# A change to a kernel

A Trainium2 kernel in Tile. Each change is traced through the code before it is run; then its result is given, and at the end why.

## The inputs

From the reference program:

~~~python
D_MODEL = 1024
BATCH = 1
SEQ = 512
DEPTH = 1
ATTN_HEADS = 8
ATTN_KV_HEADS = 2
ATTN_GROUP = ATTN_HEADS // ATTN_KV_HEADS
ATTN_HEAD_DIM = 64
ATTN_WIDTH = ATTN_HEADS * ATTN_HEAD_DIM
KV_WIDTH = ATTN_KV_HEADS * ATTN_HEAD_DIM
WINDOW = 128
ATTN_BLOCK = 128
HGRN_HEADS = 4
HGRN_DK = 128
HGRN_DV = 128
HGRN_WIDTH = HGRN_HEADS * HGRN_DK
HGRN_V_WIDTH = HGRN_HEADS * HGRN_DV
HGRN_CHUNK = 32
N_BRANCHES = 2
IN_WIDTH = ATTN_WIDTH + 2 * KV_WIDTH + 2 * HGRN_WIDTH + 2 * HGRN_V_WIDTH + N_BRANCHES * D_MODEL
PEER_HEADS = 8
PEER_N_KEYS = 128
PEER_N_EXPERTS = PEER_N_KEYS * PEER_N_KEYS
PEER_KEY_DIM = 128
PEER_TOPK = 16
PEER_TOKEN_BLOCK = 128
EPS = 1e-6
MASK_VALUE = -1e30
kernel_name = "hybrid_swa_hgrn2_peer_gated_block"
_drawn_inputs = setup_inputs
def setup_inputs(seed: int = 0) -> dict:
    key = jax.random.key(seed)
    ks = jax.random.split(key, 16)
    f32 = jnp.float32
    n = jax.random.normal
    return {
        "x": n(ks[0], (BATCH, SEQ, D_MODEL), f32),
        "norm_mix_g": 1.0 + 0.02 * n(ks[1], (DEPTH, D_MODEL), f32),
        "w_in": n(ks[2], (DEPTH, D_MODEL, IN_WIDTH), f32) * D_MODEL ** -0.5,
        "attn_sinks": n(ks[3], (DEPTH, ATTN_HEADS), f32),
        "hgrn_lb_logits": 0.1 * n(ks[4], (DEPTH + 1, HGRN_WIDTH), f32),
        "hgrn_norm_g": 1.0 + 0.02 * n(ks[5], (DEPTH, HGRN_DV), f32),
        "w_attn_proj": n(ks[6], (DEPTH, ATTN_WIDTH, D_MODEL), f32) * ATTN_WIDTH ** -0.5,
        "w_hgrn_proj": n(ks[7], (DEPTH, HGRN_V_WIDTH, D_MODEL), f32) * HGRN_V_WIDTH ** -0.5,
        "w_out": n(ks[8], (DEPTH, D_MODEL, D_MODEL), f32) * D_MODEL ** -0.5,
        "norm_ffn_g": 1.0 + 0.02 * n(ks[9], (DEPTH, D_MODEL), f32),
        "w_peer_q": n(ks[10], (DEPTH, D_MODEL, PEER_HEADS * 2 * PEER_KEY_DIM), f32) * D_MODEL ** -0.5,
        "peer_keys": n(ks[11], (DEPTH, 2, PEER_HEADS, PEER_N_KEYS, PEER_KEY_DIM), f32) * PEER_KEY_DIM ** -0.5,
        "peer_u": n(ks[12], (DEPTH, PEER_N_EXPERTS, D_MODEL), f32) * D_MODEL ** -0.5,
        "peer_v": n(ks[13], (DEPTH, PEER_N_EXPERTS, D_MODEL), f32) * PEER_HEADS ** -0.5,
        "norm_final_g": 1.0 + 0.02 * n(ks[14], (D_MODEL,), f32),
    }
def setup_inputs(seed=0):
    import zlib
    import numpy as np
    out = dict(_drawn_inputs(seed))
    spreads = {}
    factors = {'hgrn_lb_logits': 4.489, 'hgrn_norm_g': 3.296, 'norm_final_g': 8.269, 'norm_ffn_g': 3.128}
    for name, (base, spread) in spreads.items():
        noise = np.random.default_rng([zlib.crc32(name.encode()), seed]).standard_normal(out[name].shape)
        drawn = base * np.exp(spread * noise) if base else spread * noise
        out[name] = __import__('jax').numpy.asarray(drawn.astype(out[name].dtype))
    for name, factor in factors.items():
        out[name] = (out[name] * factor).astype(out[name].dtype)
    return out
~~~

## The kernel

This version passes the check below. Parts that the changes do not touch are left out, as marked.

~~~python
import numpy as np
import concourse.bass as bass
from concourse import mybir
from concourse.act_sets import SETS
F32 = mybir.dt.float32
F32R = mybir.dt.float32r
F16 = mybir.dt.float16
I32 = mybir.dt.int32
U32 = mybir.dt.uint32
AF = mybir.ActivationFunctionType
OP = mybir.AluOpType
AX = mybir.AxisListType
PSUM = bass.MemoryType.PSUM
DRAM = bass.MemoryType.DRAM
P = 128
D = 1024
KD = D // P
S = 512
NB = S // P
AH, AKV, AG, HD = 8, 2, 4, 64
HH = 4
CH = 32
PH, TK = 8, 16
NE = 128
X = 32
XR = P // X
XG = P // XR
T0 = P + X
DT = S - T0
DB = NB - 1
EPS = 1e-6
EXP_LN_SET = [s.name for s in SETS].index("natural_log_exp_and_others")
RND = 1.5 * 2.0 ** 23
EQB = 1
GS = 4096.0
GC = 4
TG = 16
QT = 4
OT = 8
LOOK = 26
LATE = 17
S4 = 3
HB = 2
VPRE = 2
GLAG = 3
GB = 4
TAILC = 2
HELD = 5
LASTU = 2
EARLY = 16
UEND = 116
TL = 2
F1 = 1.5
def host(inp):
    g = {k: np.asarray(v) for k, v in inp.items()}
    A = np.ascontiguousarray
    w = g["w_in"][0]
    o = np.cumsum([0, 512, 128, 128, 512, 512, 512, 512, 1024, 1024])
    aq, ak, av, hq, hf, hi, hg, ga, gh = [w[:, o[i]:o[i + 1]] for i in range(9)]
    aq = aq.reshape(D, AKV, AG, HD).transpose(0, 2, 1, 3).reshape(D, 512)
    def fm(m):
        return m.reshape(KD, P, m.shape[1] // P, P).transpose(2, 1, 0, 3)
    def tm(m):
        return m.reshape(KD // 2, 2, P, m.shape[1]).transpose(0, 2, 1, 3)
    wa = g["w_attn_proj"][0].reshape(AKV, AG, HD, D).transpose(1, 0, 2, 3).reshape(AG, P, KD, P)
    wh = g["w_hgrn_proj"][0].reshape(HH, P, KD, P)
    wo = g["w_out"][0]
    u = g["peer_u"][0]
    v = g["peer_v"][0]
    i = np.arange(P)
    same = (i[:, None] // CH) == (i[None, :] // CH)
    tri = (same & (i[:, None] <= i[None, :])).astype(np.float32)
    later = (same & (i[:, None] > i[None, :])).astype(np.float32)
    dist = (i[:, None] + P) - np.arange(2 * P)[None, :]
    ok = (dist >= 0) & (dist < P)
    dist = np.where(ok, dist, 1e36).astype(np.float32)
    const = np.concatenate(
        [np.eye(P, dtype=np.float32), tri, later, dist,
         np.full((P, P), 1.0 / P, np.float32),
         np.broadcast_to(np.repeat(np.arange(TK, dtype=np.float32), NB), (P, TK * NB)),
         np.broadcast_to(np.repeat(np.arange(P, dtype=np.float32), QT), (P, P * QT)),
         (i[:, None] % X == i[None, :X]).astype(np.float32)], 1)
    return {
        "x": A(g["x"][0]),
        "xt": A(g["x"][0].T.reshape(KD, P, S)),
        "gmix": A(g["norm_mix_g"][0].reshape(KD, P).T),
        "gffn": A(g["norm_ffn_g"]),
        "gfin": A(g["norm_final_g"].reshape(1, D)),
        "lb": A(g["hgrn_lb_logits"].reshape(1, 2, 512)),
        "sinks": A(g["attn_sinks"]),
        "ghg": A(g["hgrn_norm_g"].reshape(P, 1)),
        "wfm": A(np.concatenate([fm(hq), fm(aq), fm(ak), fm(av), fm(hg),
                                 np.stack([fm(ga), fm(gh)], 1).reshape(16, P, KD, P)])),
        "wtm": A(np.stack([tm(hf), tm(hi)])),
        "wmg": A(np.concatenate([wa, wh]).transpose(2, 1, 0, 3)),
        "wout": A(np.stack([tm(wo[:, :512]), tm(wo[:, 512:])])),
        "wq": A(fm(g["w_peer_q"][0])),
        "keys": A(g["peer_keys"][0].transpose(1, 0, 3, 2).reshape(2 * PH, P, NE)),
# ... lines 99 to 104 left out
def layer(nc, tc, a, out, probe=None, upto=99):
    probe = probe or (lambda *x: None)
    V, ACT, PE, POOL, SP = nc.vector, nc.scalar, nc.tensor, nc.gpsimd, nc.sync
    from contextlib import ExitStack
    es = ExitStack()
    oc = es.enter_context(tc.tile_pool(name="oc", bufs=1))
    cur = {}
    dr = es.enter_context(tc.tile_pool(name="dr", bufs=1, space=DRAM))
    uid = [0]
    def nm(s):
        uid[0] += 1
        return f"{s}_{uid[0]}"
    def bank(shape=(P, 512), tag="m"):
        pool, bufs = cur["ps"]
        return pool.tile(list(shape), F32, tag=tag, bufs=bufs[tag], name=nm("b"))
    def s4(shape, dt=F32):
        return oc.tile(list(shape), dt, tag="s4", bufs=S4, name=nm("s4"))
    def e8(shape, dt=F32):
        return oc.tile(list(shape), dt, tag="e8", bufs=3, name=nm("e8"))
    def hi_of(dst, src):
        ACT.activation(dst, src, AF.Copy)
    def lo_of(dst, src, hi):
        V.tensor_tensor(dst, src, hi.bitcast(F32), op=OP.subtract)
    def wload(src, shape, parts=1, eng=None):
        raw = s4(shape)
        n = shape[1] // parts
        for i in range(parts):
            m = slice(i * n, (i + 1) * n)
            cur["dma"] = SP.dma_start(raw[:, m], src[:, m])
        return wsplit(raw, shape, parts, eng)
    def wsplit(raw, shape, parts=1, eng=None):
        hi = oc.tile(list(shape), F32R, tag="hi", bufs=HB, name=nm("hi"))
        lo = oc.tile(list(shape), F32R, tag="lo", bufs=HB, name=nm("lo"))
        n = shape[1] // parts
        for i in range(parts):
            m = slice(i * n, (i + 1) * n)
            hi_of(hi[:, m], raw[:, m])
            (eng or V).tensor_tensor(lo[:, m], raw[:, m], hi[:, m].bitcast(F32), op=OP.subtract)
        return hi, lo
    ident = oc.tile([P, P], F32, name="ident")
    ghg = oc.tile([P, 1], F32, name="ghg")
    h20 = oc.tile([P, D], F32, name="h20")
    epst = oc.tile([P, 1], F32, name="epst")
    V.memset(epst, EPS)
    def rstd_of(src, scr, n=D):
        ss = oc.tile([P, 1], F32, tag="ss", bufs=8, name=nm("ss"))
        ACT.activation(scr, src, AF.Square, accum_out=ss)
        r = oc.tile([P, 1], F32, tag="ss", bufs=8, name=nm("rs"))
        ACT.activation(r, ss, AF.Ln, bias=epst, scale=1.0 / n)
        ACT.activation(r, r, AF.Exp, scale=-0.5)
        return r
    def exp_ln_set():
        i = mybir.InstLoadActFuncSet(name=nc.get_next_instruction_name(), ins=[], outs=[], act_func_set_id=EXP_LN_SET)
        return tc.keep_in_program_order(ACT.add_instruction(i)).ins
    def big(shape, dt):
        return oc.tile(list(shape), dt, tag="hT", bufs=2, name=nm("hT"))
    NPT = DT // TG
    zX = dr.tile([X, D], F32, name="zX")
    Gd = dr.tile([NE // GC, P, NPT, GC * TG], F32, name="Gd")
    with tc.tile_pool(name="front", bufs=1) as fr, tc.tile_pool(name="psf", bufs=1, space=PSUM) as psf:
        cur["ps"] = psf, {"p": 4, "m": 4}
        def s2(shape=(P, 512), dt=F32):
            return fr.tile(list(shape), dt, tag="s2", bufs=22, name=nm("s2"))
        def t2(shape=(P, 512), dt=F32):
            return fr.tile(list(shape), dt, tag="t2", bufs=11, name=nm("t2"))
        def gt(shape=(P, 512), dt=F32):
            return fr.tile(list(shape), dt, tag="g", bufs=20, name=nm("g"))
        gm = fr.tile([P, KD], F32, name="gm")
        ones = fr.tile([P, P], F32, name="ones")
        tri = fr.tile([P, P], F32, name="tri")
        later = fr.tile([P, P], F32, name="later")
        dist = fr.tile([P, 2 * P], F32, name="dist")
        sink = fr.tile([P, AH], F32, name="sink")
        hh_, hl_ = big([P, KD, S], F32R), big([P, KD, S], F32R)
        sumsq = fr.tile([P, S], F32, name="sumsq")
# ... lines 180 to 192 left out
        rs = fr.tile([P, S], F32, name="rs")
        rc = fr.tile([P, NB], F32, name="rc")
        def rms():
            rb = bank()
            PE.matmul(rb, ones, sumsq, start=True, stop=True)
            cb = bank((P, NB))
            for n in range(NB):
                PE.matmul(cb[:, n:n + 1], sumsq[:, n * P:(n + 1) * P], ones[:, 0:1], start=True, stop=True)
            for r, b in ((rc, cb), (rs, rb)):
                ACT.activation(r, b, AF.Ln, bias=epst, scale=P / D)
                ACT.activation(r, r, AF.Exp, scale=-0.5)
        def proj_tm(j):
            bs = [bank(tag="p") for _ in range(NB)]
            for kk in range(KD // 2):
                if j == 0:
                    tokens(2 * kk)
                wh, wl = wload(a["wtm"][j, kk], [P, 2, 512], 2 if j == 0 and kk == 0 else 1)
                if j == 0:
                    tokens(2 * kk + 1)
                if j == 0 and kk == 3:
                    with tc.issue_after(ld):
                        rms()
                for k2 in range(2):
                    k = 2 * kk + k2
                    for n in range(NB):
                        t = slice(n * P, (n + 1) * P)
                        PE.matmul(bs[n], hh_[:, k, t], wh[:, k2, :], start=k == 0, stop=False)
                        PE.matmul(bs[n], hl_[:, k, t], wh[:, k2, :], start=False, stop=False)
                        PE.matmul(bs[n], hh_[:, k, t], wl[:, k2, :], start=False, stop=k == KD - 1)
            return bs
        def mm3(b, wh, wl, rh, rl, ks, start, stop):
            for i, k in enumerate(ks):
                PE.matmul(b, wh[:, k, :], rh(i), start=start and i == 0, stop=False)
                PE.matmul(b, wh[:, k, :], rl(i), start=False, stop=False)
            for i, k in enumerate(ks):
                PE.matmul(b, wl[:, k, :], rh(i), start=False, stop=stop and i == len(ks) - 1)
        def proj_fm(ct):
            wh, wl = wload(a["wfm"][ct], [P, KD, P])
            b = bank(tag="p")
            mm3(b, wh, wl, lambda i: hh_[:, i, :], lambda i: hl_[:, i, :], range(KD), True, True)
            return b
        ktm, logf = [], []
        POOL.dma_start(gm, a["gmix"])
        POOL.dma_start(ones, a["const"][:, 5 * P:6 * P])
        ld = exp_ln_set()
        fb = proj_tm(0)
        lg = t2()
        lg1 = t2()
        ACT.dma_start(lg, a["lb"][:, 0, :].to_broadcast([P, 512]))
        ACT.dma_start(lg1, a["lb"][:, 1, :].to_broadcast([P, 512]))
        ACT.dma_start(ident, a["const"][:, 0:P])
        ACT.dma_start(tri, a["const"][:, P:2 * P])
        ACT.dma_start(later, a["const"][:, 2 * P:3 * P])
        ACT.dma_start(dist, a["const"][:, 3 * P:5 * P])
        ACT.dma_start(sink, a["sinks"].to_broadcast([P, AH]))
        ACT.dma_start(ghg, a["ghg"])
        trim = fr.tile([P, P], I32, name="trim")
        V.tensor_copy(trim, tri)
        mx = t2()
        V.tensor_tensor(mx, lg, lg1, op=OP.max)
        V.tensor_tensor(lg, lg, mx, op=OP.subtract)
        V.tensor_tensor(lg1, lg1, mx, op=OP.subtract)
# ... lines 255 to 257 left out
        V.tensor_tensor(lg1, lg, lg1, op=OP.add)
        V.reciprocal(mx, lg1)
        lb = gt()
        V.tensor_tensor(lb, lg, mx, op=OP.mult)
# ... lines 262 to 299 left out
        for i in range(2):
            z = fr.tile([P, HH, P], F32, name=f"am{i}")
# ... lines 302 to 306 left out
        for n in range(NB):
# ... lines 308 to 354 left out
            so = fr.tile([P, HH], F32, tag="sm", bufs=12, name=nm("so"))
# ... lines 356 to 373 left out
        V.tensor_tensor(kf, proj_fm(8), rs, op=OP.mult)
        vf = t2()
        V.tensor_tensor(vf, proj_fm(9), rs, op=OP.mult)
# ... lines 377 to 383 left out
        for n in range(NB):
            K = P if n == 0 else 2 * P
            k0 = 0 if n == 0 else (n - 1) * P
            hpb = 512 // K
            mx = fr.tile([P, AH], F32, tag="sm", bufs=12, name=nm("mx"))
# ... lines 389 to 402 left out
            sk = fr.tile([P, AH], F32, tag="sm", bufs=12, name=nm("sk"))
# ... lines 404 to 407 left out
            sm = fr.tile([P, AH], F32, tag="sm", bufs=12, name=nm("sm"))
# ... lines 409 to 448 left out
        oh, ol = [], []
# ... lines 450 to 496 left out
        xs_ = dr.tile([NB, P, D], F32, name="x2s")
        ld = exp_ln_set()
        gb = []
        for hf in range(2):
            gb.append(gt())
            SP.dma_start(gb[hf], a["gffn"][:, hf * 512:(hf + 1) * 512].to_broadcast([P, 512]))
        def norm2(n):
            s2_ = oc.tile([P, 2], F32, tag="s2_", bufs=4, name=nm("s2_"))
# ... lines 505 to 509 left out
            r = oc.tile([P, 1], F32, tag="ss", bufs=8, name=nm("rs"))
# ... lines 511 to 519 left out
        def turn(n, h2):
            t = slice(n * P, (n + 1) * P)
            for hf in range(2):
                b = bank((P, 4, P))
                for k in range(4):
                    PE.transpose(b[:, k, :], h2[hf][:, k * P:(k + 1) * P], ident)
                hi_of(zh[:, 4 * hf:4 * hf + 4, t], b)
                lo_of(zl[:, 4 * hf:4 * hf + 4, t], b, zh[:, 4 * hf:4 * hf + 4, t])
# ... lines 528 to 562 left out
    with tc.tile_pool(name="peer", bufs=1) as pp, tc.tile_pool(name="psp", bufs=1, space=PSUM) as psp, ExitStack() as ps:
# ... lines 564 to 566 left out
        KEEP = LOOK + LATE + E8S
        extra = [e8([P, 5, DT]) for _ in range(2)]
        extra = [t[:, i] for t in extra for i in range(5)]
        def gel_tile(c):
            i = c % KEEP
            if i < LOOK:
                return pp.tile([P, DT], F32, tag="gel", bufs=LOOK, name=nm("gel"))
            if i < LOOK + LATE:
                return cur["gel2"].tile([P, DT], F32, tag="gel2", bufs=LATE, name=nm("gel"))
            return extra[i - LOOK - LATE]
# ... lines 577 to 592 left out
        def act_chunk(c):
            for _ in act_pieces(c):
                pass
        todo = iter(range(NE))
        nu = [0]
        def fill(n):
            for _ in range(n):
                c = next(todo, None)
                if c is not None:
                    act_chunk(c)
                    nu[0] += 1
        work = []
        def piece(limit):
            while len(work) < 2 and nu[0] < limit:
                work.append(act_pieces(next(todo), True))
                next(work[-1])
                nu[0] += 1
            if work and next(work[0], 0) == 0:
                work.pop(0)
        gta = pp.tile([P, NB, PH * TK], F32, name="gta")
        i12 = pp.tile([P, 2, NB, PH * TK], F32, name="i12")
        iok = pp.tile([P, P, QT], F16, name="iok")
        axt = e8([P, 2, D])
        class Sparse:
            def __init__(self, n, w):
                self.n, self.w = n, w
                self.idx = pp.tile([P, w], I32, name=f"idx{n}")
                self.gate = gta[:, 0, :] if n == 0 else pp.tile([P, w], F32, name=f"gate{n}")
                self.act = pp.tile([P, w], F32, name=f"act{n}")
                self.wt = pp.tile([P, w], F32, name=f"wt{n}")
                self.ax = axt[:, n, :]
        sp0, sp1 = Sparse(0, PH * TK), Sparse(1, XG)
        idxt = pp.tile([P, PH * TK], I32, name="idxt")
        steps = [(sp0, "un", j) for j in range(sp0.w)] + [(sp1, "un", j) for j in range(sp1.w)] \
            + [(sp1, "v", j) for j in range(sp1.w)] + [(sp0, "v", j) for j in range(sp0.w)]
        NS = len(steps)
        gq = []
        def gather(i):
            b, src, j = steps[i]
            t = cur["ga"].tile([P, D], F32, tag="ga", bufs=GB, name=nm("ga"))
            tc.keep_in_program_order(POOL.indirect_dma_start(
                out=t, out_offset=None, in_=a[src], in_offset=bass.IndirectOffsetOnAxis(ap=b.idx[:, j:j + 1], axis=0)))
            gq.append(t)
        def sparse(i):
            t = gq.pop(0)
            b, src, j = steps[i]
            if src == "un":
                V.scalar_tensor_tensor(t, t, 1.0, h20, op0=OP.mult, op1=OP.mult, accum_out=b.act[:, j:j + 1])
                if j == b.w - 1:
                    ACT.activation(b.act, b.act, AF.Gelu)
                    V.tensor_tensor(b.wt, b.act, b.gate, op=OP.mult)
                    if b is sp0:
                        for r in range(XR):
                            POOL.dma_start(h20[r * X:(r + 1) * X, :], zX)
            elif j == 0:
                V.tensor_scalar(b.ax, t, b.wt[:, j:j + 1], None, op0=OP.mult)
            else:
                V.scalar_tensor_tensor(b.ax, t, b.wt[:, j:j + 1], b.ax, op0=OP.mult, op1=OP.add)
        nga, nsp = [0], [0]
        def pace(goal, after):
            while nga[0] < min(goal, NS):
                gather(nga[0])
                nga[0] += 1
                if nga[0] > GLAG:
                    with tc.issue_after(after):
                        sparse(nsp[0])
                    nsp[0] += 1
        with tc.tile_pool(name="win", bufs=1) as wp:
            iota = wp.tile([P, TK, NB], F16, name="iota")
            io32 = wp.tile([P, TK, NB], F32, name="io32")
            SP.dma_start(io32, a["const"][:, 6 * P:6 * P + TK * NB].rearrange("p (a n) -> p a n", n=NB))
            V.tensor_copy(iota, io32)
            iok32 = wp.tile([P, P, QT], F32, name="iok32")
            SP.dma_start(iok32, a["const"][:, 6 * P + TK * NB:6 * P + TK * NB + P * QT].rearrange("p (i t) -> p i t", t=QT))
            V.tensor_copy(iok, iok32)
            def w16(shape, dt, tag, bufs=2):
                return wp.tile(list(shape), dt, tag=tag, bufs=bufs, name=nm(tag))
            NK = (P, NB, TK)
            def route(h, tv, ti):
                hs = slice(h * TK, (h + 1) * TK)
                v1, v2 = tv[:, 0], tv[:, 1]
                cand = w16((P, NB, 64), F32, "cand")
                V.tensor_tensor(cand[:, :, 0:16], v1[:, :, 0:1].to_broadcast([P, NB, 16]), v2, op=OP.add)
                V.tensor_tensor(cand[:, :, 16:40].rearrange("p h (a b) -> p h a b", a=3),
                                v1[:, :, 1:4].unsqueeze(3).to_broadcast([P, NB, 3, 8]),
                                v2[:, :, 0:8].unsqueeze(2).to_broadcast([P, NB, 3, 8]), op=OP.add)
                V.tensor_tensor(cand[:, :, 40:56].rearrange("p h (a b) -> p h a b", a=4),
                                v1[:, :, 4:8].unsqueeze(3).to_broadcast([P, NB, 4, 4]),
                                v2[:, :, 0:4].unsqueeze(2).to_broadcast([P, NB, 4, 4]), op=OP.add)
                V.tensor_tensor(cand[:, :, 56:64], v1[:, :, 8:16],
                                v2[:, :, 0:1].to_broadcast([P, NB, 8]), op=OP.add)
                best = w16(NK, F32, "best")
                pos = w16(NK, U32, "pos")
                for n in range(NB):
                    c2 = w16((P, 64), F32, "c2")
                    V.max(best[:, n, 0:8], cand[:, n, :])
                    V.max_index(pos[:, n, 0:8], best[:, n, 0:8], cand[:, n, :])
                    V.match_replace(out=c2, in_to_replace=best[:, n, 0:8], in_values=cand[:, n, :],
                                    imm_value=-3.0e38)
                    V.max(best[:, n, 8:16], c2)
                    V.max_index(pos[:, n, 8:16], best[:, n, 8:16], c2)
                gate = gta[:, :, hs]
                ge = w16(NK, F32, "ge")
                nb_ = w16((P, NB), F32, "nb")
                V.tensor_scalar(nb_, best[:, :, 0], -1.0, None, op0=OP.mult)
                sm = w16((P, NB), F32, "gsm")
                for n in range(NB):
                    ACT.activation(ge[:, n], best[:, n], AF.Exp, bias=nb_[:, n:n + 1], accum_out=sm[:, n:n + 1])
                V.reciprocal(sm, sm)
                for n in range(NB):
                    ACT.activation(gate[:, n], ge[:, n], AF.Copy, scale=sm[:, n:n + 1])
                k16 = w16((P, 2, TK, NB), F16, "k16")
                for w in range(2):
                    ACT.activation(k16[:, w].rearrange("p a n -> p n a"), ti[:, w], AF.Copy)
                pf = w16(NK, F32, "pf")
                ACT.activation(pf, pos, AF.Copy)
                x8 = w16(NK, F32, "x8")
                ACT.activation(x8, pos, AF.Copy, scale=0.125, bias=-0.4375)
                x4 = w16(NK, F32, "x4")
                ACT.activation(x4, pos, AF.Copy, scale=0.25, bias=-0.375)
                yield
                af = w16(NK, F32, "af")
                tf = w16(NK, F32, "tf")
                V.tensor_scalar(tf, pf, RND - 48.0, RND, op0=OP.add, op1=OP.max)
                V.scalar_tensor_tensor(tf, x8, RND - 1.0, tf, op0=OP.add, op1=OP.max)
                V.scalar_tensor_tensor(tf, x4, RND - 6.0, tf, op0=OP.add, op1=OP.max)
                ACT.activation(af, tf, AF.Copy, bias=-RND)
                st = w16(NK, F32, "st")
                V.tensor_scalar(st, af, 8.0, 8.0, op0=OP.mult, op1=OP.add)
                V.scalar_tensor_tensor(st, af, 16.0, st, op0=OP.mult, op1=OP.min)
                V.tensor_scalar(tf, af, 4.0, 24.0, op0=OP.mult, op1=OP.add)
                V.tensor_tensor(st, st, tf, op=OP.min)
                V.scalar_tensor_tensor(st, af, 48.0, st, op0=OP.add, op1=OP.min)
                r16 = w16((P, 2, TK, NB), F16, "r16")
                ACT.activation(r16[:, 0].rearrange("p k n -> p n k"), af, AF.Copy)
                V.tensor_tensor(r16[:, 1].rearrange("p k n -> p n k"), pf, st, op=OP.subtract)
                shape = [P, 2 * TK, TK, NB]
                eq = w16(shape, F16, "eq", EQB)
                V.tensor_tensor(eq, iota.unsqueeze(1).to_broadcast(shape),
                                r16.rearrange("p w k n -> p (w k) n").unsqueeze(2).to_broadcast(shape),
                                op=OP.is_equal)
                e4 = eq.rearrange("p (w k) a n -> p w k (a n)", w=2)
                V.tensor_tensor(e4, e4, k16.rearrange("p w a n -> p w (a n)").unsqueeze(2)
                                .to_broadcast([P, 2, TK, TK * NB]), op=OP.mult)
                for m_ in (8, 4, 2):
                    V.tensor_tensor(eq[:, :, 0:m_, :], eq[:, :, 0:m_, :], eq[:, :, m_:2 * m_, :], op=OP.add)
                V.tensor_tensor(i12[:, :, :, hs].rearrange("p w n k -> p w k n"),
                                eq[:, :, 0, :].rearrange("p (w k) n -> p w k n", w=2),
                                eq[:, :, 1, :].rearrange("p (w k) n -> p w k n", w=2), op=OP.add)
            tv = ti = None
            routing = iter(())
            for hp in range(2 * PH):
                h, p_ = divmod(hp, 2)
                if p_ == 0:
                    tv = w16((P, 2, NB, TK), F32, "tv", 3)
                    ti = w16((P, 2, NB, TK), U32, "ti", 3)
                ky = wp.tile([P, NE], F32, tag="ky", bufs=3, name=nm("ky"))
                SP.dma_start(ky, a["keys"][hp])
                if hp == 0:
                    q = q0
                else:
                    wh, wl = wload(a["wq"][hp], [P, KD, P])
                    b = bank()
                    mm3(b, wh, wl, lambda k: zh[:, k, :], lambda k: zl[:, k, :], range(KD), True, True)
                    q = wp.tile([P, S], F32, tag="qp", bufs=2, name=nm("qp"))
                    ACT.activation(q, b, AF.Copy)
                sb = bank((P, NB, NE))
                for n in range(NB):
                    PE.matmul(sb[:, n, :], q[:, n * P:(n + 1) * P], ky, start=True, stop=True)
                fill(int(F1 * (hp + 1)) - int(F1 * hp))
                next(routing, None)
                for n in range(NB):
                    sc = sb[:, n, :]
                    v_, i_ = tv[:, p_, n, :], ti[:, p_, n, :]
                    m = wp.tile([P, NE], F32, tag="mr", bufs=4, name=nm("mr"))
                    V.max(v_[:, 0:8], sc)
                    V.max_index(i_[:, 0:8], v_[:, 0:8], sc)
                    V.match_replace(out=m, in_to_replace=v_[:, 0:8], in_values=sc, imm_value=-3.0e38)
                    V.max(v_[:, 8:16], m)
                    V.max_index(i_[:, 8:16], v_[:, 8:16], m)
                if p_ == 1:
                    routing = route(h, tv, ti)
            for _ in routing:
                pass
            for n, dst in ((0, sp0.idx), (1, idxt)):
                e = w16((P, PH * TK), F32, "e")
                V.scalar_tensor_tensor(e, i12[:, 0, n, :], float(NE), i12[:, 1, n, :], op0=OP.mult, op1=OP.add)
                ACT.activation(dst, e, AF.Copy)
            for r in range(XR):
                p_, c_ = slice(r * X, (r + 1) * X), slice(r * XG, (r + 1) * XG)
                SP.dma_start(sp1.idx[p_, :], idxt[0:X, c_])
                SP.dma_start(sp1.gate[p_, :], gta[0:X, 1, c_])
        cur["ga"] = ps.enter_context(tc.tile_pool(name="gap", bufs=1, reuse_waits="tile"))
        cur["gel2"] = ps.enter_context(tc.tile_pool(name="gel2", bufs=1, reuse_waits="tile"))
        with tc.tile_pool(name="gb", bufs=1, reuse_waits="tile") as gp:
            iT = gp.tile([P, 2, DT], F16, name="iT")
            gs = gp.tile([P, DT], F32, name="gs")
            g16 = gp.tile([P, 2, DT], F16, name="g16")
            fill(2)
            for n in range(1, NB):
                f = X if n == 1 else 0
                t = slice((n - 1) * P - X + f, n * P - X)
                b = bank((P, 4, P))
                for w in range(2):
                    PE.transpose(b[:, w, :], i12[:, w, n, :], ident)
                PE.transpose(b[:, 2, :], gta[:, n, :], ident)
                ACT.activation(iT[:, :, t], b[:, 0:2, f:], AF.Copy)
                ACT.activation(gs[:, t], b[:, 2, f:], AF.Copy, scale=GS)
                V.tensor_copy(g16[:, 0, t], gs[:, t])
                V.tensor_tensor(g16[:, 1, t], gs[:, t], g16[:, 0, t], op=OP.subtract)
            NQ = OT // QT
            shape = [P, NQ, P, QT]
            for s_ in range(NPT):
                G_ = gp.tile([P, NE, TG], F32, tag="G", bufs=2, name=nm("G"))
                for o in range(TG // OT):
                    t = slice(s_ * TG + o * OT, s_ * TG + (o + 1) * OT)
                    def row(x):
                        return x.rearrange("p (q t) -> p q t", t=QT).unsqueeze(2).to_broadcast(shape)
                    ioq = iok.unsqueeze(1).to_broadcast(shape)
                    oh = gp.tile([P, 3, NQ, P, QT], F16, tag="oh", bufs=2, name=nm("oh"))
                    V.tensor_tensor(oh[:, 0], ioq, row(iT[:, 0, t]), op=OP.is_equal)
                    V.tensor_tensor(oh[:, 2], ioq, row(iT[:, 1, t]), op=OP.is_equal)
                    V.tensor_tensor(oh[:, 1], oh[:, 2], row(g16[:, 0, t]), op=OP.mult)
                    last = V.tensor_tensor(oh[:, 2], oh[:, 2], row(g16[:, 1, t]), op=OP.mult)
                    for q in range(NQ):
                        b = bank((P, QT, P))
                        for i in range(QT):
                            for w in range(2):
                                lastg = tc.keep_in_program_order(PE.matmul(b[:, i, :], oh[:, 0, q, :, i], oh[:, 1 + w, q, :, i], start=w == 0, stop=w == 1))
                        m = o * OT + q * QT
                        ACT.activation(G_[:, :, m:m + QT].rearrange("p c t -> p t c"), b, AF.Copy)
                        piece(KEEP - HELD)
                ACT.dma_start(Gd.rearrange("g p s f -> s p g f")[s_], G_.rearrange("p (g c) t -> p g (c t)", c=GC))
                pace((s_ + 1) // 3, last.ins)
        late = ps.enter_context(tc.tile_pool(name="late", bufs=1, reuse_waits="tile"))
        cur["late"] = late
        acc = [[bank() for _ in range(2)] for _ in range(DB)]
        fold = late.tile([P, X], F32, name="fold")
        SP.dma_start(fold, a["const"][:, 6 * P + TK * NB + P * QT:])
        vraw = {}
        def v_load(c):
            if c < NE:
                vraw[c] = late.tile([P, D], F32, tag="vr", bufs=2, name=nm("vr"))
                SP.dma_start(vraw[c], a["vc"][c])
        gts = {}
        def g_load(g):
            if g < NE // GC:
                gts[g] = late.tile([P, NPT, GC * TG], F32, tag="gt", bufs=2, name=nm("gt"))
                return SP.dma_start(gts[g], Gd[g])
        with tc.issue_after(lastg.ins):
            fill(KEEP - nu[0] - LASTU)
        for c in range(VPRE):
            v_load(c)
        g0 = g_load(0)
        pace(EARLY, last.ins)
        with tc.issue_after(lastg.ins), tc.issue_after(g0.ins):
            fill(LASTU)
        def scale_of(ss, n):
            r = oc.tile([P, 1], F32, tag="ss", bufs=8, name=nm("rs"))
            with tc.issue_after(ld):
                ACT.activation(r[0:n, :], ss, AF.Ln, bias=epst[0:n, :], scale=1.0 / D)
                ACT.activation(r[0:n, :], r[0:n, :], AF.Exp, scale=-0.5)
            return r[0:n, :]
        def final_rows(y, add, t, n):
            s2_ = oc.tile([P, 2], F32, tag="s2_", bufs=4, name=nm("s2_"))
            sq = s4([P, D])
            for hf in range(2):
                d = slice(hf * 512, (hf + 1) * 512)
                V.tensor_tensor(y[:, d], y[:, d], add[hf], op=OP.add)
                ACT.activation(sq[0:n, d], y[:, d], AF.Square, accum_out=s2_[0:n, hf:hf + 1])
            ss = oc.tile([P, 1], F32, tag="ss", bufs=8, name=nm("rs"))
            V.tensor_tensor(ss[0:n, :], s2_[0:n, 0:1], s2_[0:n, 1:2], op=OP.add)
            r = scale_of(ss[0:n, :], n)
            for hf in range(2):
                d = slice(hf * 512, (hf + 1) * 512)
                V.scalar_tensor_tensor(y[:, d], y[:, d], r, gf[0:n, d], op0=OP.mult, op1=OP.mult)
                (SP, ACT)[hf].dma_start(out[t:t + n, d], y[:, d])
        todo_u = NE - nu[0]
        nu0 = nu[0]
        ready = []
        for c in range(NE):
            if c % GC == 0:
                g_load(c // GC + 1)
            gtile = gts[c // GC][:, :, (c % GC) * TG:(c % GC + 1) * TG]
            v_load(c + VPRE)
            vh, vl = wsplit(vraw.pop(c), [P, D])
            w = late.tile([P, DT], F32, tag="w", bufs=2, name=nm("w"))
            V.scalar_tensor_tensor(w.rearrange("p (s t) -> p s t", t=TG), gel.pop(c).rearrange("p (s t) -> p s t", t=TG),
                                   1.0 / GS, gtile, op0=OP.mult, op1=OP.mult)
            whi = late.tile([P, DT], F32R, tag="whi", bufs=2, name=nm("whi"))
            hi_of(whi, w)
            wlo = late.tile([P, DT], F32R, tag="wlo", bufs=2, name=nm("wlo"))
            last = V.tensor_tensor(wlo, w, whi.bitcast(F32), op=OP.subtract)
            ready.append((c, whi, wlo, vh, vl))
            if c < NE - TL or c == NE - 1:
                for tb in range(DB):
                    t = slice(tb * P, min(tb * P + P, DT))
                    m = t.stop - t.start
                    for i, whi, wlo, vh, vl in ready:
                        for hf in range(2):
                            d = slice(hf * 512, (hf + 1) * 512)
                            PE.matmul(acc[tb][hf][0:m, :], whi[:, t], vh[:, d], start=i == 0, stop=False)
                            PE.matmul(acc[tb][hf][0:m, :], whi[:, t], vl[:, d], start=False, stop=False)
                            PE.matmul(acc[tb][hf][0:m, :], wlo[:, t], vh[:, d], start=False, stop=i == NE - 1)
                ready = []
            fill(min(NE, nu0 + -(-todo_u * (c + 1) // UEND)) - nu[0])
            share = (c + 1 + nu[0] - nu0) / (NE - TAILC + todo_u)
            if c == NE - 8:
                ld = exp_ln_set()
                yt = [e8([P, 2, D]) for _ in range(2)]
                ys = [yt[n // 2][:, n % 2, :] for n in range(NB)]
                gf = h20
                SP.dma_start(gf, a["gfin"].to_broadcast([P, D]))
                xf = xs_.rearrange("n p d -> (n p) d")
                yx = s4([P, D])
                SP.dma_start(yx[0:X, :], xf[P:T0])
                for n in range(NB):
                    t = T0 + (n - 1) * P if n else 0
                    m = min(P, S - t)
                    SP.dma_start(ys[n][0:m, :], xf[t:t + m])
            if c == NE - 6:
                assert nsp[0] >= NS - sp0.w
                bs = []
                for hf in range(2):
                    bs.append(bank(tag="p"))
                    PE.matmul(bs[hf][0:X, :], fold[:, 0:X], sp1.ax[:, hf * 512:(hf + 1) * 512], start=True, stop=True)
                final_rows(yx[0:X, :], [b[0:X, :] for b in bs], P, X)
            pace(EARLY + (NS - EARLY) * share, last.ins)
        while nsp[0] < NS:
            sparse(nsp[0])
            nsp[0] += 1
        final_rows(ys[0], [sp0.ax[:, 0:512], sp0.ax[:, 512:]], 0, P)
        for n in range(DB):
            m = min(P, DT - n * P)
            final_rows(ys[n + 1][0:m, :], [acc[n][hf][0:m, :] for hf in range(2)], T0 + n * P, m)
    es.close()
def kernel(**inputs):
# ... lines 930 to 934 left out
    args = {k: nc.dram_tensor(k, v.shape, mybir.dt.from_np(v.dtype), kind="ExternalInput").ap()
            for k, v in arrays.items()}
    out = nc.dram_tensor("out", (S, D), F32, kind="ExternalOutput").ap()
# ... lines 938 to 942 left out
~~~

## The check

Each version is built for the chip and then run in the instruction-level simulator with its race detector on. The run must end, and the outputs must be finite and agree with the reference within bounds. A version can fail by a data race, a semaphore race, a deadlock, NaN or inf, wrong values, a read of memory that it has not written, or a refusal by the build. The simulator fills memory that was never written with NaN and refuses most reads of bytes that still belong to an earlier tile. Tile gives a tile its slot at its first write; tiles of one tag take their slots in the order in which the code first writes them, while other ready work may be reordered; a deadlock over slots is found when the kernel is built.

## Change 1, to the kernel above

~~~diff
--- before.py
+++ after.py
@@ -35,8 +35,8 @@
 GS = 4096.0
 GC = 4
 TG = 16
-QT = 4
-OT = 8
+QT = 8
+BT = 4
 LOOK = 26
 LATE = 17
 S4 = 3
@@ -44,7 +44,7 @@
 VPRE = 2
 GLAG = 3
 GB = 4
-TAILC = 2
+TAILC = 5
 HELD = 5
 LASTU = 2
 EARLY = 16
@@ -77,7 +77,7 @@
     const = np.concatenate(
         [np.eye(P, dtype=np.float32), tri, later, dist,
          np.full((P, P), 1.0 / P, np.float32),
-         np.broadcast_to(np.repeat(np.arange(TK, dtype=np.float32), NB), (P, TK * NB)),
+         np.broadcast_to(np.repeat(np.arange(TK, dtype=np.float32), 2 * NB), (P, TK * 2 * NB)),
          np.broadcast_to(np.repeat(np.arange(P, dtype=np.float32), QT), (P, P * QT)),
          (i[:, None] % X == i[None, :X]).astype(np.float32)], 1)
     return {
@@ -232,7 +232,7 @@
             mm3(b, wh, wl, lambda i: hh_[:, i, :], lambda i: hl_[:, i, :], range(KD), True, True)
             return b
         ktm, logf = [], []
-        POOL.dma_start(gm, a["gmix"])
+        ACT.dma_start(gm, a["gmix"])
         POOL.dma_start(ones, a["const"][:, 5 * P:6 * P])
         ld = exp_ln_set()
         fb = proj_tm(0)
@@ -658,32 +658,35 @@
                         sparse(nsp[0])
                     nsp[0] += 1
         with tc.tile_pool(name="win", bufs=1) as wp:
-            iota = wp.tile([P, TK, NB], F16, name="iota")
-            io32 = wp.tile([P, TK, NB], F32, name="io32")
-            SP.dma_start(io32, a["const"][:, 6 * P:6 * P + TK * NB].rearrange("p (a n) -> p a n", n=NB))
-            V.tensor_copy(iota, io32)
+            io32 = wp.tile([P, TK, 2 * NB], F32, name="io32")
+            SP.dma_start(io32, a["const"][:, 6 * P:6 * P + TK * 2 * NB].rearrange("p (a n) -> p a n", n=2 * NB))
+            iotas = {}
+            for n in (NB, 2 * NB):
+                iotas[n] = wp.tile([P, TK, n], F16, name=f"iota{n}")
+                V.tensor_copy(iotas[n], io32[:, :, 0:n])
             iok32 = wp.tile([P, P, QT], F32, name="iok32")
-            SP.dma_start(iok32, a["const"][:, 6 * P + TK * NB:6 * P + TK * NB + P * QT].rearrange("p (i t) -> p i t", t=QT))
+            SP.dma_start(iok32, a["const"][:, 6 * P + TK * 2 * NB:6 * P + TK * 2 * NB + P * QT].rearrange("p (i t) -> p i t", t=QT))
             V.tensor_copy(iok, iok32)
             def w16(shape, dt, tag, bufs=2):
                 return wp.tile(list(shape), dt, tag=tag, bufs=bufs, name=nm(tag))
-            NK = (P, NB, TK)
-            def route(h, tv, ti):
-                hs = slice(h * TK, (h + 1) * TK)
+            def route(h0, tv, ti):
+                NB2 = tv.shape[2]
+                NK = (P, NB2, TK)
+                iota = iotas[NB2]
                 v1, v2 = tv[:, 0], tv[:, 1]
-                cand = w16((P, NB, 64), F32, "cand")
-                V.tensor_tensor(cand[:, :, 0:16], v1[:, :, 0:1].to_broadcast([P, NB, 16]), v2, op=OP.add)
+                cand = w16((P, NB2, 64), F32, "cand")
+                V.tensor_tensor(cand[:, :, 0:16], v1[:, :, 0:1].to_broadcast([P, NB2, 16]), v2, op=OP.add)
                 V.tensor_tensor(cand[:, :, 16:40].rearrange("p h (a b) -> p h a b", a=3),
-                                v1[:, :, 1:4].unsqueeze(3).to_broadcast([P, NB, 3, 8]),
-                                v2[:, :, 0:8].unsqueeze(2).to_broadcast([P, NB, 3, 8]), op=OP.add)
+                                v1[:, :, 1:4].unsqueeze(3).to_broadcast([P, NB2, 3, 8]),
+                                v2[:, :, 0:8].unsqueeze(2).to_broadcast([P, NB2, 3, 8]), op=OP.add)
                 V.tensor_tensor(cand[:, :, 40:56].rearrange("p h (a b) -> p h a b", a=4),
-                                v1[:, :, 4:8].unsqueeze(3).to_broadcast([P, NB, 4, 4]),
-                                v2[:, :, 0:4].unsqueeze(2).to_broadcast([P, NB, 4, 4]), op=OP.add)
+                                v1[:, :, 4:8].unsqueeze(3).to_broadcast([P, NB2, 4, 4]),
+                                v2[:, :, 0:4].unsqueeze(2).to_broadcast([P, NB2, 4, 4]), op=OP.add)
                 V.tensor_tensor(cand[:, :, 56:64], v1[:, :, 8:16],
-                                v2[:, :, 0:1].to_broadcast([P, NB, 8]), op=OP.add)
+                                v2[:, :, 0:1].to_broadcast([P, NB2, 8]), op=OP.add)
                 best = w16(NK, F32, "best")
                 pos = w16(NK, U32, "pos")
-                for n in range(NB):
+                for n in range(NB2):
                     c2 = w16((P, 64), F32, "c2")
                     V.max(best[:, n, 0:8], cand[:, n, :])
                     V.max_index(pos[:, n, 0:8], best[:, n, 0:8], cand[:, n, :])
@@ -691,17 +694,19 @@
                                     imm_value=-3.0e38)
                     V.max(best[:, n, 8:16], c2)
                     V.max_index(pos[:, n, 8:16], best[:, n, 8:16], c2)
-                gate = gta[:, :, hs]
+                    if n == NB - 1 and NB2 > NB:
+                        yield
                 ge = w16(NK, F32, "ge")
-                nb_ = w16((P, NB), F32, "nb")
+                nb_ = w16((P, NB2), F32, "nb")
                 V.tensor_scalar(nb_, best[:, :, 0], -1.0, None, op0=OP.mult)
-                sm = w16((P, NB), F32, "gsm")
-                for n in range(NB):
+                sm = w16((P, NB2), F32, "gsm")
+                for n in range(NB2):
                     ACT.activation(ge[:, n], best[:, n], AF.Exp, bias=nb_[:, n:n + 1], accum_out=sm[:, n:n + 1])
                 V.reciprocal(sm, sm)
-                for n in range(NB):
-                    ACT.activation(gate[:, n], ge[:, n], AF.Copy, scale=sm[:, n:n + 1])
-                k16 = w16((P, 2, TK, NB), F16, "k16")
+                for n in range(NB2):
+                    h = h0 + n // NB
+                    ACT.activation(gta[:, n % NB, h * TK:(h + 1) * TK], ge[:, n], AF.Copy, scale=sm[:, n:n + 1])
+                k16 = w16((P, 2, TK, NB2), F16, "k16")
                 for w in range(2):
                     ACT.activation(k16[:, w].rearrange("p a n -> p n a"), ti[:, w], AF.Copy)
                 pf = w16(NK, F32, "pf")
@@ -723,29 +728,33 @@
                 V.tensor_scalar(tf, af, 4.0, 24.0, op0=OP.mult, op1=OP.add)
                 V.tensor_tensor(st, st, tf, op=OP.min)
                 V.scalar_tensor_tensor(st, af, 48.0, st, op0=OP.add, op1=OP.min)
-                r16 = w16((P, 2, TK, NB), F16, "r16")
+                r16 = w16((P, 2, TK, NB2), F16, "r16")
                 ACT.activation(r16[:, 0].rearrange("p k n -> p n k"), af, AF.Copy)
                 V.tensor_tensor(r16[:, 1].rearrange("p k n -> p n k"), pf, st, op=OP.subtract)
-                shape = [P, 2 * TK, TK, NB]
+                shape = [P, 2 * TK, TK, NB2]
                 eq = w16(shape, F16, "eq", EQB)
                 V.tensor_tensor(eq, iota.unsqueeze(1).to_broadcast(shape),
                                 r16.rearrange("p w k n -> p (w k) n").unsqueeze(2).to_broadcast(shape),
                                 op=OP.is_equal)
                 e4 = eq.rearrange("p (w k) a n -> p w k (a n)", w=2)
                 V.tensor_tensor(e4, e4, k16.rearrange("p w a n -> p w (a n)").unsqueeze(2)
-                                .to_broadcast([P, 2, TK, TK * NB]), op=OP.mult)
+                                .to_broadcast([P, 2, TK, TK * NB2]), op=OP.mult)
                 for m_ in (8, 4, 2):
                     V.tensor_tensor(eq[:, :, 0:m_, :], eq[:, :, 0:m_, :], eq[:, :, m_:2 * m_, :], op=OP.add)
-                V.tensor_tensor(i12[:, :, :, hs].rearrange("p w n k -> p w k n"),
-                                eq[:, :, 0, :].rearrange("p (w k) n -> p w k n", w=2),
-                                eq[:, :, 1, :].rearrange("p (w k) n -> p w k n", w=2), op=OP.add)
+                for i in range(NB2 // NB):
+                    hs = slice((h0 + i) * TK, (h0 + i + 1) * TK)
+                    ns = slice(i * NB, (i + 1) * NB)
+                    V.tensor_tensor(i12[:, :, :, hs].rearrange("p w n k -> p w k n"),
+                                    eq[:, :, 0, ns].rearrange("p (w k) n -> p w k n", w=2),
+                                    eq[:, :, 1, ns].rearrange("p (w k) n -> p w k n", w=2), op=OP.add)
             tv = ti = None
             routing = iter(())
             for hp in range(2 * PH):
                 h, p_ = divmod(hp, 2)
-                if p_ == 0:
-                    tv = w16((P, 2, NB, TK), F32, "tv", 3)
-                    ti = w16((P, 2, NB, TK), U32, "ti", 3)
+                two = h < PH - 2
+                if p_ == 0 and not (two and h % 2):
+                    tv = w16((P, 2, NB * (1 + two), TK), F32, "tv", 3)
+                    ti = w16((P, 2, NB * (1 + two), TK), U32, "ti", 3)
                 ky = wp.tile([P, NE], F32, tag="ky", bufs=3, name=nm("ky"))
                 SP.dma_start(ky, a["keys"][hp])
                 if hp == 0:
@@ -763,15 +772,18 @@
                 next(routing, None)
                 for n in range(NB):
                     sc = sb[:, n, :]
-                    v_, i_ = tv[:, p_, n, :], ti[:, p_, n, :]
+                    n_ = n + NB * (two and h % 2)
+                    v_, i_ = tv[:, p_, n_, :], ti[:, p_, n_, :]
                     m = wp.tile([P, NE], F32, tag="mr", bufs=4, name=nm("mr"))
                     V.max(v_[:, 0:8], sc)
                     V.max_index(i_[:, 0:8], v_[:, 0:8], sc)
                     V.match_replace(out=m, in_to_replace=v_[:, 0:8], in_values=sc, imm_value=-3.0e38)
                     V.max(v_[:, 8:16], m)
                     V.max_index(i_[:, 8:16], v_[:, 8:16], m)
-                if p_ == 1:
-                    routing = route(h, tv, ti)
+                if p_ == 1 and not (two and h % 2 == 0):
+                    for _ in routing:
+                        pass
+                    routing = route(h - two, tv, ti)
             for _ in routing:
                 pass
             for n, dst in ((0, sp0.idx), (1, idxt)):
@@ -794,33 +806,31 @@
                 t = slice((n - 1) * P - X + f, n * P - X)
                 b = bank((P, 4, P))
                 for w in range(2):
-                    PE.transpose(b[:, w, :], i12[:, w, n, :], ident)
+                    PE.transpose(b[:, w, :], i12[:, 1 - w, n, :], ident)
                 PE.transpose(b[:, 2, :], gta[:, n, :], ident)
                 ACT.activation(iT[:, :, t], b[:, 0:2, f:], AF.Copy)
                 ACT.activation(gs[:, t], b[:, 2, f:], AF.Copy, scale=GS)
-                V.tensor_copy(g16[:, 0, t], gs[:, t])
-                V.tensor_tensor(g16[:, 1, t], gs[:, t], g16[:, 0, t], op=OP.subtract)
-            NQ = OT // QT
-            shape = [P, NQ, P, QT]
+                V.tensor_copy(g16[:, 1, t], gs[:, t])
+                V.tensor_tensor(g16[:, 0, t], gs[:, t], g16[:, 1, t], op=OP.subtract)
+            shape = [P, 2, P, QT]
+            ioq = iok.unsqueeze(1).to_broadcast(shape)
             for s_ in range(NPT):
                 G_ = gp.tile([P, NE, TG], F32, tag="G", bufs=2, name=nm("G"))
-                for o in range(TG // OT):
-                    t = slice(s_ * TG + o * OT, s_ * TG + (o + 1) * OT)
-                    def row(x):
-                        return x.rearrange("p (q t) -> p q t", t=QT).unsqueeze(2).to_broadcast(shape)
-                    ioq = iok.unsqueeze(1).to_broadcast(shape)
-                    oh = gp.tile([P, 3, NQ, P, QT], F16, tag="oh", bufs=2, name=nm("oh"))
-                    V.tensor_tensor(oh[:, 0], ioq, row(iT[:, 0, t]), op=OP.is_equal)
-                    V.tensor_tensor(oh[:, 2], ioq, row(iT[:, 1, t]), op=OP.is_equal)
-                    V.tensor_tensor(oh[:, 1], oh[:, 2], row(g16[:, 0, t]), op=OP.mult)
-                    last = V.tensor_tensor(oh[:, 2], oh[:, 2], row(g16[:, 1, t]), op=OP.mult)
-                    for q in range(NQ):
-                        b = bank((P, QT, P))
-                        for i in range(QT):
+                for o in range(TG // QT):
+                    t = slice(s_ * TG + o * QT, s_ * TG + (o + 1) * QT)
+                    oh = gp.tile([P, 3, P, QT], F16, tag="oh", bufs=2, name=nm("oh"))
+                    V.tensor_tensor(oh[:, 1:3], ioq, iT[:, :, t].unsqueeze(2).to_broadcast(shape), op=OP.is_equal)
+                    last = V.tensor_tensor(oh[:, 0:2], oh[:, 1:2].to_broadcast(shape),
+                                           g16[:, :, t].unsqueeze(2).to_broadcast(shape), op=OP.mult)
+                    for q in range(QT // BT):
+                        b = bank((P, BT, P))
+                        for i in range(BT):
                             for w in range(2):
-                                lastg = tc.keep_in_program_order(PE.matmul(b[:, i, :], oh[:, 0, q, :, i], oh[:, 1 + w, q, :, i], start=w == 0, stop=w == 1))
-                        m = o * OT + q * QT
-                        ACT.activation(G_[:, :, m:m + QT].rearrange("p c t -> p t c"), b, AF.Copy)
+                                lastg = tc.keep_in_program_order(PE.matmul(
+                                    b[:, i, :], oh[:, 2, :, q * BT + i], oh[:, 1 - w, :, q * BT + i],
+                                    start=w == 0, stop=w == 1))
+                        m = o * QT + q * BT
+                        ACT.activation(G_[:, :, m:m + BT].rearrange("p c t -> p t c"), b, AF.Copy)
                         piece(KEEP - HELD)
                 ACT.dma_start(Gd.rearrange("g p s f -> s p g f")[s_], G_.rearrange("p (g c) t -> p g (c t)", c=GC))
                 pace((s_ + 1) // 3, last.ins)
@@ -828,7 +838,7 @@
         cur["late"] = late
         acc = [[bank() for _ in range(2)] for _ in range(DB)]
         fold = late.tile([P, X], F32, name="fold")
-        SP.dma_start(fold, a["const"][:, 6 * P + TK * NB + P * QT:])
+        SP.dma_start(fold, a["const"][:, 6 * P + TK * 2 * NB + P * QT:])
         vraw = {}
         def v_load(c):
             if c < NE:
@@ -888,9 +898,9 @@
                 for tb in range(DB):
                     t = slice(tb * P, min(tb * P + P, DT))
                     m = t.stop - t.start
-                    for i, whi, wlo, vh, vl in ready:
-                        for hf in range(2):
-                            d = slice(hf * 512, (hf + 1) * 512)
+                    for hf in range(2):
+                        d = slice(hf * 512, (hf + 1) * 512)
+                        for i, whi, wlo, vh, vl in ready:
                             PE.matmul(acc[tb][hf][0:m, :], whi[:, t], vh[:, d], start=i == 0, stop=False)
                             PE.matmul(acc[tb][hf][0:m, :], whi[:, t], vl[:, d], start=False, stop=False)
                             PE.matmul(acc[tb][hf][0:m, :], wlo[:, t], vh[:, d], start=False, stop=i == NE - 1)
@@ -918,10 +928,11 @@
                     PE.matmul(bs[hf][0:X, :], fold[:, 0:X], sp1.ax[:, hf * 512:(hf + 1) * 512], start=True, stop=True)
                 final_rows(yx[0:X, :], [b[0:X, :] for b in bs], P, X)
             pace(EARLY + (NS - EARLY) * share, last.ins)
-        while nsp[0] < NS:
-            sparse(nsp[0])
-            nsp[0] += 1
-        final_rows(ys[0], [sp0.ax[:, 0:512], sp0.ax[:, 512:]], 0, P)
+            if c == NE - 3:
+                while nsp[0] < NS:
+                    sparse(nsp[0])
+                    nsp[0] += 1
+                final_rows(ys[0], [sp0.ax[:, 0:512], sp0.ax[:, 512:]], 0, P)
         for n in range(DB):
             m = min(P, DT - n * P)
             final_rows(ys[n + 1][0:m, :], [acc[n][hf][0:m, :] for hf in range(2)], T0 + n * P, m)
~~~

### Trace

1. Hunks in order.
 - Constants: `QT` 4→8, `OT` removed, `BT = 4` new, `TAILC` 2→5.
 - `const`: the iota block grows from 64 to 128 columns and the `iok` block from 512 to 1024.
 - `gm` is loaded from the ACT queue.
 - `win`: `io32` widened, two `iotas`, `iok32` offset moved.
 - `route`: takes a 4- or 8-block tile (`NB2`), has an extra yield, and writes `gta` and `i12` per head.
 - `hp` loop: heads 0..5 are paired, with a drain before each new generator.
 - One-hot stage: `iT` and `g16` planes swapped, `oh` is `[P,3,P,QT]`, and there are two wide vector operations.
 - `fold` offset; `acc` loop order; `final_rows(ys[0])` moved to `c == NE - 3`.

2. Do the constant columns match their readers? Eye, tri, later, dist (2P) and ones fill 6P = 768. The iota block is `np.repeat(arange(16), 8)`, 128 columns, read as 768:896 with `n=2 * NB`, so element [a, n] equals a. `io32[:, :, 0:4]` and `[:, :, 0:8]` therefore both hold a. `iok` reads 896:1920 as (i, t) with t=8, matching `np.repeat(arange(P), QT)`. `fold` reads from 1920 to the end, which is X = 32 columns. All three offsets agree. `iotas` are named `iota4` and `iota8`, each copied before `route` can read it.

3. `gm` on ACT: a plain fp32 load with no cast. `tokens` is left out, but it reads the same tile, so Tile tracks the write. Its issue precedes `exp_ln_set()` and waits on nothing.

4. Pairing, run by hand. hp=0: h=0, `two` true, so `tv` is [P,2,8,16]. hp=1 (p_=1) fills plane 1 at `n_` 0..3, and no route starts because h%2 == 0. hp=2: h=1, no new tile, `n_` = 4..7. hp=3: plane 1, blocks 4..7; the empty `routing` drains and `route(1 - 1)` starts. All 2·8·16 elements of `tv` and `ti` are then written.
 hp=4: `next` runs `best` blocks 0..3 and yields at n=3. hp=5 reaches the second yield. hp=6 finishes. hp=7 drains nothing and starts `route(2)`. hp=11 starts `route(4)`.
 hp=12: `two` false for h=6, tile [P,2,4,16], and `NB * (two and h % 2)` = NB·False = 0. hp=13 advances `route(4)` to its second yield, then the `for _ in routing` drain completes it before `route(6)`. hp=14 and 15 run `route(6)`; hp=15 starts `route(7)`; the loop after drains it. All eight heads are written.

5. Can two generators interleave first writes of one tag and lock slots? Each is exhausted before the next starts, so `cand`, `best`, `eq` (one slot) and the rest are first written in series. `tv` and `ti` have three slots, with at most the tile being filled and the one being routed alive. No cycle forms.

6. Destinations inside `route`. For n=0..7, `h = h0 + n // NB` and `n % NB` select `gta[:, n % NB, h*16:(h+1)*16]`; n=5 in the first pair gives h=1, block 1. The `i12` loop takes `ns` = 0:4 for h0 and 4:8 for h0+1, with shapes [P,2,16,4] on all operands. The folds at m_=8,4,2 leave a=0 and a=1, which the last add combines. Indices up to 127 are exact in fp16. `h` and `n` are local to the generator, so the outer loop's names are not disturbed.

7. One-hot planes. `iT[:, 0]` is now `i12[:, 1]` and `iT[:, 1]` is `i12[:, 0]`. `oh[:, 1:3]` gets plane 1 = one-hot of the second index and plane 2 = one-hot of the first. The matmul's stationary operand is `oh[:, 2]`, formerly the one-hot of `i12[:, 0]`: same matrix. `g16[:, 1]` is the fp16 value and `g16[:, 0]` the remainder, written in that order.

8. Does `oh[:, 0:2] = oh[:, 1:2] * g16` destroy its own input? The walk has plane as the outer dimension. Trips 0..1023 read plane 1 and write plane 0; trips 1024..2047 read plane 1 at x and write plane 1 at the same x. No earlier write lands on a byte read later. A dual-port mode would split this walk in halves, but the Trainium skill's VectorE page states that `tensor_tensor` has no 2-port mode, only 1x and 2x_1P, where pairs stay adjacent. Plane 2 is untouched. The overlap is sound.

9. Token index and PSUM. o=0,1 and q=0,1: m = 0,4,8,12. Column `q * BT + i` of `t` is token s_·16 + o·8 + q·4 + i, and it reaches `G_[:, :, m + i]`. Each bank is 4·128 fp32 = 2 KiB. Every column group opens and closes before the next `start`; by the PSUM page `first_mm` clears bits, not data, so finished columns survive. `piece` still runs four times per `s_`. Matmul column step is 8 elements, within legal range.

10. Space. `oh` stays 3·128·8·2 = 6144 B, and `iok` grows by 1024 B. `win` comes to about 44032 B, while `gap` 16384 + `gel2` 23936 + `gb` 32896 = 73216 B occupy that region later, so `win` does not set the peak.
 Peak, from printed tiles padded to 32 B: `oc` = 512+32+4096+32+256+12288+24576+8192+8192+32768+128 = 91072. `peer` = 36608+2048+4096+2048+1536+512+512 = 47360. Total with 73216 is 211648 B, against about 212,800: about 1,200 B free. Tiles in the left-out lines (`q0`, `act_pieces`) could matter; the total shown fits.

11. `acc` order. With c < 126, `ready` holds one chunk; at c=127 it holds 126 and 127, both in two-slot tags. `start=i == 0` opens each bank once and `stop` falls on i=127. Swapping the loops changes only the bank order.

12. Does the drain at c=125 find all gathers issued? The denominator is 123 + todo_u. At c=122, with `nu[0]` = 128 since `UEND` = 116, share = (123 + todo_u)/(123 + todo_u) = 1, so the goal is NS = 128+32+32+128 = 320 and `nga` = 320, `nsp` = 317. At c=125 the loop pops the last three entries of `gq`, so `sp0.ax` is complete. At c=126 and 127 `min(goal, NS)` issues nothing.
 Earlier, at c=122, the assert needs `nsp` ≥ 192; c=121 has already brought it above 300.

13. Moved `final_rows(ys[0])`: `ys`, `gf` and `ld` are set at c=120. Steps 0..159, which read `h20`, are traced before `gf` overwrites it. The order of `s4`, `ss` and `s2_` tiles is still yx, ys[0], ys[1] onward. Its ACT and vector work depends on gathers already issued, not on later chunks, so no wait closes a circle.

14. Weighing: no printed line gives a race, a stale read or a wrong index. The riskiest new access is the overlapping multiply of step 8, closed by the outer plane order in `oh[:, 0:2]` and the missing 2-port mode. The residual doubt is the margin of about 1,200 B and whether an unseen line names `OT`. The forecast is a pass.

Verdict before the run: it passes the check (chance of passing: 80 in 100).

### Result

The version passed the check.

## Why change 1 passed

A near version read memory that it had not written, or went out of bounds:

~~~text
RuntimeError: Attempt to read data for sbuf tensor i12_3075 (id: 404) accessed memory that's potentially conflicting with
  - dist_77 (line 176, 
~~~

From that version to this one:

~~~diff
--- before.py
+++ after.py
@@ -782,4 +782,6 @@
                     V.max_index(i_[:, 8:16], v_[:, 8:16], m)
                 if p_ == 1 and not (two and h % 2 == 0):
+                    for _ in routing:
+                        pass
                     routing = route(h - two, tv, ti)
             for _ in routing:
~~~

The weakest place is the hand-over between route generators. A paired generator now yields twice, the first time at `if n == NB - 1 and NB2 > NB:`, so it needs three `next(routing, None)` calls. `route(0)`, started at hp=3, gets them at hp=4, 5 and 6; `route(2)`, started at hp=7, at hp=8, 9 and 10. `route(4)`, started at hp=11, gets only hp=12 and 13, because heads 6 and 7 are unpaired and hp=13 already builds `route(6)`.

The near version lacks `for _ in routing:` / `pass` there. Its `route(4)` is dropped at the second yield, after its `gta` writes but before its `V.tensor_tensor(i12[:, :, :, hs]...` writes. Columns 64:96 of `i12`, both planes and all four blocks, are then never written. The message reports a read of `i12` meeting bytes of `dist`, an earlier tile. The first reader in code order is `V.scalar_tensor_tensor(e, i12[:, 0, n, :], ...)`; that it is the read reported is likely, since the message names no instruction.

The deciding rule comes from the code: a Python generator that is dropped emits none of its remaining instructions. The check's refusal of stale bytes exposes it.

The trace in hindsight. The forecast was right. Step 4 decided it: it runs `route(4)` to its second yield at hp=13 and has the drain complete it before `route(6)`. It did not say that the `i12` writes of heads 4 and 5 hang on that drain, and step 14 ranked the overlapping multiply as riskier. Recounted: 211648 B in step 10 leaves about 1,200 B of about 212,800, and step 12 reaches 320 gathers at c=122. The pass settles for the checker the space margin and the possible unseen use of `OT`. It also bears out step 8's overlap in the simulator only; for the chip that rests on the VectorE page. Step 3 touches the left-out `tokens`, and step 10 could not count the left-out tiles.

To carry over. When a change adds a yield to a generator that is advanced a fixed number of times, count the advances against the yields at every hand-over, above all where the spacing changes, and check that a drain runs the remaining writes before the variable is reassigned.
